# A change to a kernel

A Trainium2 kernel in raw Bass. Each change is traced through the code before it is run; then its result is given, and at the end why.

## The inputs

From the reference program:

~~~python
D_MODEL = 1024
BATCH = 1
SEQ = 256
DEPTH = 4
CTX_LEN = 256
GRID_W = 64
N_MIXERS = 3
WIDTH = D_MODEL
POOL_WINDOWS = (2, 4, 8, 16)
N_POOL_GROUPS = 4
POOL_GROUP = WIDTH // N_POOL_GROUPS
HEAD_DIM = 64
N_HEADS = WIDTH // HEAD_DIM
WIN_ROWS_MAX = 8
WIN_COLS = 16
CONV_WIDTH = 3
EPS = 1e-6
N_POOL_LAYERS = (DEPTH + 2) // 3
N_NA_LAYERS = (DEPTH + 1) // 3
N_CONV_LAYERS = DEPTH // 3
DEPTH_2 = 2
CHUNK = 64
D_HEAD = 64
QBLOCK = 128
ROPE_THETA = 10000.0
A_HEADS = 4
A_DV = 2 * D_HEAD
B_HEADS = 8
B_LOOKBACK = 8
B_BAND = (B_LOOKBACK + 1) * CHUNK
B_MAX_REL = 256
B_REL_SIZE = CHUNK + B_MAX_REL
C_HEADS = 4
C_DV = 2 * D_HEAD
N_BRANCH = 3
D_FF = 2816
A_QK = A_HEADS * 2 * D_HEAD
A_V = A_HEADS * A_DV
B_QKV = B_HEADS * D_HEAD
C_QK = C_HEADS * D_HEAD
C_V = C_HEADS * C_DV
SPLITS = (A_QK, A_QK, A_V, B_QKV, B_QKV, B_QKV, C_QK, C_QK, C_V, C_V, N_BRANCH * D_MODEL)
IN_COLS = sum(SPLITS)
_drawn_inputs = setup_inputs
def setup_inputs(seed=0):
    out = dict(first_inputs(seed))
    for name, value in second_inputs(seed + 1).items():
        if name != "x":
            out[name + "_2"] = value
    return out
def setup_inputs(seed=0):
    import zlib
    import numpy as np
    out = dict(_drawn_inputs(seed))
    spreads = {}
    factors = {'norm_g': 2.746,
     'na_rpb': 8.0,
     'conv_db': 8.0,
     'ffn1_norm_2': 3.905,
     'a_q_norm_2': 7.157,
     'a_k_norm_2': 6.998,
     'a_lambda_k1_2': 3.426,
     'a_subln_2': 13.165,
     'b_q_norm_2': 8.0,
     'b_k_norm_2': 8.0,
     'c_out_norm_2': 6.845,
     'ffn2_norm_2': 3.981,
     'b_rel_bias_2': 3.465}
    for name, (base, spread) in spreads.items():
        noise = np.random.default_rng([zlib.crc32(name.encode()), seed]).standard_normal(out[name].shape)
        drawn = base * np.exp(spread * noise) if base else spread * noise
        out[name] = __import__('jax').numpy.asarray(drawn.astype(out[name].dtype))
    for name, factor in factors.items():
        out[name] = (out[name] * factor).astype(out[name].dtype)
    return out
~~~

## The kernel

This version passes the check below. Parts that the changes do not touch are left out, as marked.

~~~python
from contextlib import ExitStack
import concourse.bass as bass
from concourse import mybir
F32 = mybir.dt.float32
F32R = mybir.dt.float32r
ALU = mybir.AluOpType
ACT = mybir.ActivationFunctionType
AX = mybir.AxisListType
P = 128
D = 1024
SEQ = 256
NT = SEQ // P
KC = D // P
EPS = 1e-6
DEPTH = 4
HD = 64
GRID_W = 64
# ... lines 18 to 20 left out
LAYERS = 2
FF = 2816
# ... lines 23 to 28 left out
SLOTS = 8
SLOT = 1024
# ... lines 31 to 42 left out
C_COND, C_FFN1, C_MIX, C_FFN2, C_PSCALE, C_DW, C_DB, C_ADAB, C_NORMG = 0, 16, 32, 48, 64, 80, 104, 112, 208
NCOL = 240
# ... lines 45 to 49 left out
POOL_REACH = max(POOL_WINDOWS) // 2
# ... lines 51 to 64 left out
MIX_TURNS = ((AK, 4), (AK + 256, 6), (AQ, 0), (AQ + 256, 2), (BK, 12), (BK + 256, 14), (BQ, 8), (BQ + 256, 10), (CK, 18), (CQ, 16))
# ... lines 66 to 70 left out
MIX_Y = {1: (41, 4, 8, 12), 0: (45, 6, 0, 4), 2: (49, 4, 16, 20)}
# ... lines 72 to 93 left out
    def one(self, what):
        self.n += 1
        self.marks[self.name, what] = self.n
        return 1
    def count(self, what):
        return self.marks.get((self.name, what), 1)
def on(base, step, i):
    return base if i is None else i * step + base
def free(ap, dims, at=0):
    return bass.AP(ap.tensor, ap.offset + at, [list(ap.ap[0])] + [list(d) for d in dims])
def program(nc, I, out, marks):
# ... lines 105 to 108 left out
    with ExitStack() as ctx:
# ... lines 110 to 114 left out
        w_hi = sb("w_hi", [P, SLOTS, SLOT], F32R)
        w_lo = nc.alloc_sbuf_tensor_at("w_lo", [P, SLOTS, SLOT], F32R, offset=nc.lookup_mloc(raw).addr)
        act_rows = sb("act_rows", [P, 2 * KC + 24, SEQ])
        full = sb("full", [P, 2048])
        x_res = sb("x_res", [P, NT, D])
# ... lines 120 to 122 left out
        ident = sb("ident", [P, P])
        diag_mask = sb("diag_mask", [P, 2 * P])
        na_mask = sb("na_mask", [P, SEQ])
        cols = sb("cols", [P, NCOL])
# ... lines 127 to 140 left out
        xt_hi, xt_lo = ([act_rows_r[:, (2 * s + low) * KC:(2 * s + low + 1) * KC, :] for s in range(2)] for low in range(2))
        qt, qk_hi = act_rows[:, 2 * KC:2 * KC + 24, :], act_rows_r[:, 2 * KC:2 * KC + 24, :]
        proj_r = nc.alloc_sbuf_tensor_at("proj_r", [P, NT * IN_COLS], F32R, offset=nc.lookup_mloc(proj).addr)
        ps = ctx.enter_context(nc.psum_tensor("ps", [P, 8, 512], F32))
# ... lines 145 to 150 left out
        group_used = sem("group_used")
# ... lines 152 to 158 left out
        final_gain_in = sem("final_gain_in")
# ... lines 160 to 162 left out
        pe_done, act_done, dve_done = sem("pe_done"), sem("act_done"), sem("dve_done")
        pe_s, act_s, dve_s, part_s = (Signal(x, n, marks) for x, n in ((pe_done, "pe"), (act_done, "act"), (dve_done, "dve"), (ada_part, "part")))
# ... lines 165 to 174 left out
        def ada_sum(a, c, dims, at=0):
# ... lines 176 to 200 left out
        def na_rows_of(u, dims, at=0):
# ... lines 202 to 205 left out
        def map_squares(i, dims, at=0):
            return free(proj[:, 0:1], dims, GATES + 1024 + (i % 2) * 768 + at)
        def map_turned(i, dims, at=0, rows=slice(0, P)):
# ... lines 209 to 223 left out
        def hidden_buffer(j):
            return (1, 0, 1)[j // 4]
# ... lines 226 to 244 left out
        def both_streams(chunk, low=False):
# ... lines 246 to 257 left out
        def x_made(engine, stage, t, nb):
            if t == 1:
                engine.wait_ge(acc_free[(B0[stage] + nb) % 2], reads(B0[stage] + nb))
            else:
                engine.wait_ge(dve_done, dve_s.count(("x", stage, t, nb)))
        def head_rope(m, half=None):
            at, n = ((0, HD) if half is None else (NT * HD + half * 32, 32))
            return free(qt[:, 0:1, 0:1], [[HD, NT], [0, 8], [1, n]], 20 * SEQ + m * 256 + at)
        def plain_rope(half=None):
# ... lines 267 to 272 left out
        def pj(col, n, width, t=None, at=0, p0=0, p1=P):
            base = proj[p0:p1, 0:1]
            if t is None:
                return free(base, [[width, NT], [1, n]], at + col)
            return free(base, [[1, n]], at + t * width + col)
        block = ctx.enter_context(nc.Block())
        @block.sync
        def _(sp):
            sent = [0]
            def send(src, dst_shape, i=None):
                g = sent[0]
                slot, prev = g % SLOTS, g - SLOTS
                if prev >= 0:
                    sp.wait_ge(group_used, on(prev + 1, 8, i))
                dst = free(raw[:, slot, 0:1], dst_shape)
                sp.dma_start(dst, src).then_inc(raw_in[slot], 16)
                sent[0] += 1
            def ada_weights(a, some=range(4)):
                v = I["ada_w"][ADA_ORDER[a] // ADA_COLS].rearrange("(c p) n -> p c n", p=P)
                for k in some:
                    before = a - 2 if a <= ADA_PAIRED else a - 1
                    if before >= 0:
                        sp.wait_ge(ada_used, 4 * before + k + 1)
# ... lines 296 to 304 left out
            def keep_map(l, i):
                sp.wait_ge(dve_done, dve_s.count(("map_t", l, i)))
                if maps_before(l, i):
                    sp.wait_ge(maps_in[i % 2], 64 * maps_before(l, i))
                sp.dma_start(map_rows[i % 2], map_squares(i, [[1, 768]])).then_inc(maps_kept[i % 2], 16)
            def place_map(l, i):
                sp.wait_ge(maps_kept[i % 2], 16 * (maps_before(l, i) + 1))
                sp.wait_ge(pe_done, pe_s.count(("ao", l, i - 2)))
                for kq in range(4):
                    src = bass.AP(map_rows.tensor, i % 2 * P * 768 + 192 * kq, [[768, 32], [32 * 768, 4], [1, 192]])
                    sp.dma_start(map_turned(i, [[192, 4], [1, 192]], 0, slice(32 * kq, 32 * kq + 32)), src).then_inc(maps_in[i % 2], 16)
            def narrow(w, blocks, nw, stage=None, prev=None, order=None, layer=None):
                v = w.rearrange("(c p) n -> p c n", p=P)
                def groups(n0, n, i=None):
                    for j in range(n * 4):
                        b = on(n0 + j // 4, 2, i)
                        c = (j % 4) * 2
                        send(v[:, c:c + 2, bass.ds(b * nw, nw)], [[nw, 2], [1, nw]], i)
                if stage:
                    for g in range(4 * blocks):
                        b, c = order[g // 4] if order else g // 4, (g % 4) * 2
                        send(v[:, c:c + 2, b * nw:(b + 1) * nw], [[nw, 2], [1, nw]])
                        if stage == "p0_in" and g == 1:
                            sp.dma_start(free(proj[:, 0:1], [[D, NT], [1, D]], CTX_RES),
                                         I["ctx"].rearrange("a (t p) d -> p (a t) d", p=P)).then_inc(ctx_in, 16)
                            ada_weights(2)
                            ada_weights(3)
                        if g == 7 and prev:
                            for nb in range(2):
                                x_made(sp, prev, 1, nb)
                            if prev == "p0_out":
                                sp.wait_ge(scratch_in, 16)
                                load_bias(0)
                                load_bias(1)
                        if stage == "na_in" and g == 16:
                            keep_gates(1)
                        for a in ada_sent(stage, g):
                            ada_weights(a)
                        if layer is not None:
                            for i in range(MIX_B, MIX_SOFT):
                                if g == SLOTS + MAP_PLACED[i]:
                                    place_map(layer, i)
                                if g == SLOTS + MAP_KEPT[i]:
                                    keep_map(layer, i)
                    return
                if blocks >= 4:
                    with sp.Fori(0, blocks // 2) as i:
# ... lines 352 to 355 left out
            def wide(w, chunks):
                k = chunks // 8
                if k > 1:
                    with sp.Fori(0, k) as i:
                        for j in range(8):
                            send(w[bass.ds(i * 1024 + j * P, P), :], [[1, D]], i)
# ... lines 362 to 367 left out
            def send_table(dst, src):
                sp.dma_start(dst, src).then_inc(table_in, 16)
            def tables_of(l, part):
# ... lines 371 to 376 left out
                if part == 1:
# ... lines 378 to 380 left out
                    if l == 0:
                        sp.wait_ge(rel_in, 16 * 2 * LAYERS)
# ... lines 383 to 389 left out
            def keep_rel(l):
                for o, n in ((0, REL_ROW), (REL_ROW, REL_PITCH - REL_ROW)):
                    sp.dma_start(rel_rows[l, :, o:o + n], bass.AP(I["rel"].tensor, l * REL_ROW, [[0, P], [1, n]])).then_inc(rel_in, 16)
            def keep_gates(l):
                sp.wait_ge(dve_done, dve_s.count(("gate_cols", l)))
# ... lines 395 to 397 left out
            def gate_rows(l, slots, free_at):
                sp.wait_ge(gate_kept, gates_kept(l))
                sp.wait_ge(ada_used, free_at)
                for s, (where, o) in enumerate(slots):
                    sp.dma_start(free(where[:, 0:1], [[P, KC], [1, P]], o),
                                 bass.AP(gate_scratch.tensor, 2 * D * l + P * s, [[0, P], [2 * P, KC], [1, P]])).then_inc(gate_in[s], 16)
# ... lines 404 to 413 left out
            sp.wait_ge(param_in, 16 * PARAMS)
# ... lines 415 to 417 left out
            for j in range(8):
                if j < 6:
                    sp.wait_ge(dve_done, dve_s.count(("na_l", 2 * j + 1)))
# ... lines 421 to 453 left out
            for t, nb in ((0, 0), (0, 1), (1, 0)):
                half = slice(nb * 512, (nb + 1) * 512)
                x_made(sp, last_sum, t, nb)
                sp.dma_start(tile_rows[:, t, half], x_res[:, t, half]).then_inc(out_done, 16)
            quarter = slice(512, 768)
            sp.wait_ge(dve_done, dve_s.count(("last_quarter", 0)))
            sp.dma_start(tile_rows[:, 1, quarter], x_res[:, 1, quarter]).then_inc(out_done, 16)
            sp.wait_ge(out_done, 80)
        @block.gpsimd
        def _(pool):
# ... lines 464 to 473 left out
            first = G0["na_in"] + 24
# ... lines 475 to 489 left out
        def _(act):
            parts = [0]
            def split(n, i=None):
                for _ in range(n):
                    s = parts[0]
                    g = s
                    if g >= GROUPS:
                        return
                    act.wait_ge(raw_in[g % SLOTS], on(16 * (g // SLOTS + 1), 16, i))
                    act.activation(w_hi[:, g % SLOTS, :], raw[:, g % SLOTS, :],
                                   ACT.Copy).then_inc(hi_done, 1)
                    parts[0] += 1
# ... lines 502 to 511 left out
            act.wait_ge(dve_done, dve_s.count("cols"))
            act.activation(free(cond[:, 0:1, 0:1], [[1, 2], [32, KC]]), free(cols[:, 0:1], [[8, 2], [1, 8]], C_COND), ACT.Silu).then_inc(act_done, act_s.one("cond"))
# ... lines 514 to 536 left out
            def rows_normed(key, t):
                act.wait_ge(dve_done, dve_s.count(("rinv", key, t)))
                act.activation(pj(t * D, D, D, t=0), stream(t), ACT.Copy, scale=rstat[:, t:t + 1]).then_inc(act_done, act_s.one(("xn", key, t)))
# ... lines 540 to 633 left out
                        load(free(qt[:, 0:1, 0:1], [[1, D]]), bass.AP(I["final_g"].tensor, 0, [[0, P], [1, D]]), final_gain_in)
# ... lines 635 to 763 left out
            def ffn(name, l):
                stage = f"{name}_in{l}"
                g, b = G0[stage], B0[stage]
                late = (name, l) == ("f1", 0)
                def pair(n, i=None, ahead=0):
                    split(4 - ahead, i)
                    act.wait_ge(group_used, on(g + 8 * n + 3 + 1, 8, i))
                    rows = pj(0, FF, FF)[:, :, bass.ds(on(n * 512, 512, i), 512)]
                    if late:
                        for t in range(NT):
                            last = act.activation(rows[:, t], ps[:, 2 * (b % 2) + t, :], ACT.Silu, scale=rstat[:, t:t + 1])
                    else:
                        last = act.activation(rows, ps[:, 2 * (b % 2):2 * (b % 2) + 2, :], ACT.Silu)
                    last.then_inc(acc_free[b % 2], 1)
                    split(4, i)
                key = f"{name}h{l}"
                def high_of_hidden(j):
                    act.wait_ge(dve_done, dve_s.count(("tp", key, j // 2)))
                    if j >= 8:
                        act.wait_ge(group_used, G0[f"{name}_down{l}"] + 2 * (j - 8) + 1 + 1)
                    elif j >= 4:
                        act.wait_ge(group_used, end_of(stage) + 1)
                    act.activation(xt_hi[hidden_buffer(j)][:, 2 * (j % 4):2 * (j % 4) + 2, :], ps[:, 4 + j % 4, :].rearrange(
                        "p (c n) -> p c n", c=2), ACT.Copy).then_inc(act_done, act_s.one(("xhi", key, 0, j)))
                if late:
                    act.wait_ge(dve_done, dve_s.count(("rinv", "f10", 1)))
                pair(0, ahead=1 if late else 0)
                with act.Fori(0, FF_PAIRS - 2) as i:
                    pair(1, i)
                parts[0] += 8 * (FF_PAIRS - 3)
                pair(FF_PAIRS - 1)
                for j in range(4):
                    split(1)
                    high_of_hidden(j)
                act.wait_ge(group_used, end_of(stage) + 1)
                if late:
                    for t in range(NT):
                        last = act.activation(pj(FF_PAIRS * 512, FF_REST, FF)[:, t], ps[:, 2 * (b % 2) + t, 0:FF_REST], ACT.Silu,
                                              scale=rstat[:, t:t + 1])
                else:
                    last = act.activation(pj(FF_PAIRS * 512, FF_REST, FF), ps[:, 2 * (b % 2):2 * (b % 2) + 2, 0:FF_REST], ACT.Silu)
# ... lines 805 to 809 left out
            def mix(l):
# ... lines 811 to 814 left out
                def square(n):
# ... lines 816 to 818 left out
                    act.activation(pj(MIX_SCRATCH + 512, 512, IN_COLS), pair_of(n),
                                   ACT.Square).then_inc(act_done, act_s.one(("hsq", l, n)))
                def root(n):
                    act.wait_ge(dve_done, dve_s.count(("hss", l, n)))
                    c = MIX_STAT[n]
                    act.activation(rstat[:, c:c + 16], stat[:, c:c + 16], ACT.Sqrt, bias=eps[:],
                                   scale=1.0 / HD).then_inc(act_done, act_s.one(("hrms", l, n)))
                def turned(k):
                    act.wait_ge(pe_done, pe_s.count(("tp", f"q{l}", 0, k)))
                    chunk = MIX_TURNS[k][1]
                    act.activation(qt[:, chunk:chunk + 2, :], ps[:, 4 + k % 2, :].rearrange("p (c n) -> p c n", c=2),
                                   ACT.Copy, scale=0.125 if k >= 2 else 1.0).then_inc(act_done, act_s.one(("qt", l, k)))
                def evicted(n, how):
                    act.wait_ge(group_used, g + 4 * n + 4)
                    act.activation(pj(MIX_ORDER[n] * 512, 512, IN_COLS), pair_of(n), how).then_inc(acc_free[(b + n) % 2], 1)
# ... lines 834 to 852 left out
                def y_high(br):
                    _, bank, hi, _ = MIX_Y[br]
# ... lines 855 to 936 left out
            load(diag_mask[:], I["diag_mask"], const_in)
            load(na_mask[:], I["na_mask"], const_in)
            load(rope[:], I["rope"], const_in)
# ... lines 940 to 947 left out
            def squares(what, t, nb, src, out, at):
                act.activation(pj(at + t * D + nb * 512, 512, D, t=0), src, ACT.Square,
                               accum_out=out).then_inc(act_done, act_s.one((what, t, nb)))
            def squares_of_x(t, nb):
                x_made(act, "p3_out", t, nb)
                squares("fin_x", t, nb, x_res[:, t, nb * 512:(nb + 1) * 512], stat[:, 2 * t + nb:2 * t + nb + 1], 2 * D)
            def squares_of_xg(t, nb):
                act.wait_ge(dve_done, dve_s.count(("xg", t, nb)))
                squares("fin_xg", t, nb, pj(t * D + nb * 512, 512, D, t=0), stat[:, 4 + 2 * t + nb:5 + 2 * t + nb], 4 * D)
            def both_roots(t):
                act.wait_ge(act_done, act_s.count(("fin_xg", t, 1)))
                act.wait_ge(dve_done, dve_s.count(("fin_b", t)))
                act.activation(rstat[:, t:t + 1], stat[:, 5 + 2 * t:6 + 2 * t], ACT.Sqrt, bias=stat[:, 12 + t:13 + t],
                               scale=1.0 / D).then_inc(act_done, act_s.one(("rms", "f10", t)))
                act.activation(rstat[:, 2 + t:3 + t], stat[:, 8 + t:9 + t], ACT.Sqrt, scale=1.0 / D).then_inc(act_done, act_s.one(("fin_r", t)))
            def highs(t, some):
                for u in some:
                    high_of_normed("f10", t, "p3_out", C_FFN1, u)
            split(4)
            squares_of_x(0, 0)
            squares_of_xg(0, 0)
            squares_of_x(0, 1)
            highs(0, (0, 1))
            highs(0, (2, 3))
            squares_of_xg(0, 1)
            squares_of_x(1, 0)
            squares_of_xg(1, 0)
            highs(1, (0, 1))
            split(1)
            highs(1, (2, 3))
            squares_of_x(1, 1)
            squares_of_xg(1, 1)
            both_roots(0)
            both_roots(1)
            for l in range(LAYERS):
                prev = f"f2_down{l - 1}" if l else "p3_out"
                if l:
                    after_half(f"f1{l}", prev, 4, C_FFN1 + 8 * l)
# ... lines 986 to 990 left out
            tile_rows, quarter = out.rearrange("a (t p) d -> p (a t) d", p=P), slice(768, 1024)
            act.wait_ge(dve_done, dve_s.count(("last_quarter", 1)))
            act.dma_start(tile_rows[:, 1, quarter], x_res[:, 1, quarter]).then_inc(out_done, 16)
        @block.tensor
        def _(pe):
# ... lines 996 to 999 left out
                    pe.wait_ge(reader.sem, reader.count(what))
            def mm3(o, t, chunk, hi, lo, start, stop, s=None):
                s, at = t // 2 if s is None else s, slice((t % 2) * P, (t % 2 + 1) * P)
                h, c = xt_hi[s][:, chunk, at], xt_lo[s][:, chunk, at]
                pe.matmul(o, h, hi, start=start, stop=False)
                pe.matmul(o, h, lo, start=False, stop=False)
                return pe.matmul(o, c, hi, start=False, stop=stop)
            def bank_of(b, t):
                return 2 * (b % 2) + t % 2 + 4 * (t // 2)
            def weights(g, i=None):
                pe.wait_ge(lo_done, on(g + 1, 8, i))
                return g % SLOTS
            def ada_products(a, bank):
                for k in range(4):
                    pe.wait_ge(ada_in[ada_place(a)][k], ada_loads(a))
                    for c in range(2):
                        m = 2 * k + c
                        for j in range(4):
                            last = pe.matmul(ps[32 * j:32 * j + 32, bank, 0:P], cond[:, m, :],
                                             free(ada_slot(k, a), [[P, 4], [1, 32]], c * 512 + 32 * j), start=m == 0, stop=m == KC - 1)
# ... lines 1020 to 1033 left out
                    pe.wait_ge(dve_done, dve_s.count(("xn", key, t)))
                turn_units(key, t, range(units_of(t)))
            def turn_units(key, t, some):
                n = KC // units_of(t)
                for u in some:
                    bank = turn_bank(key, t, u)
                    read_out(bank)
                    for c in range(n):
                        last = pe.transpose(ps[:, bank, c * P:(c + 1) * P], pj(t * D + (n * u + c) * P, P, D, t=0), ident[:])
                    last.then_inc(pe_done, pe_s.one(("tp", key, t, u)))
                    held[bank] = (dve_s, ("xt", key, t, u))
            def turn_gained(t, nb):
                turned.add(("f10", t))
                pe.wait_ge(dve_done, dve_s.count(("xg", t, nb)))
                turn_units("f10", t, (2 * nb, 2 * nb + 1))
            def first_block(stage, nw, key, tiles=(0, 1), turns={}):
                b, g, prev = B0[stage], G0[stage], stage_before(stage)
                if (key, 0) not in turned:
                    turn_tile(key, 0)
                for t in tiles:
                    x_made(pe, prev, t, 0)
                    for k in range(4):
                        if key == "f10" and t == 0 and k == 3:
# ... lines 1057 to 1064 left out
                        for c in range(2):
                            last = mm3(ps[:, bank_of(b, t), 0:nw], t, 2 * k + c, w_hi[:, s, c * nw:(c + 1) * nw],
                                       w_lo[:, s, c * nw:(c + 1) * nw], k == 0 and c == 0, k == 3 and c == 1)
                        if t == len(tiles) - 1:
                            last.then_inc(group_used, 1)
                    if key == "f10" and t == 0:
                        turn_gained(1, 1)
            def one_block(b, g, nw, tiles, i=None, ada={}, after=None, ctx_key=None, between=None):
                pe.wait_ge(acc_free[(b - 2) % 2], reads(b - 2, i))
                for k in range(4):
                    s = weights(g + k, i)
                    if k in ada and ada[k] not in ADA_SUMMED:
                        modulation(b, ada)
                    for t in tiles:
                        if after is not None and k == (0 if len(tiles) > NT else 1) and t == tiles[-2]:
                            pe.wait_ge(ada_read, after + 1)
                        if ctx_key and k == 0 and t >= 2:
                            if t == 2:
                                for held_bank in range(4, 8):
                                    read_out(held_bank)
                            pe.wait_ge(dve_done, dve_s.count(("xt", ctx_key, t, 1)))
                        for c in range(2):
                            last = mm3(ps[:, bank_of(b, t), 0:nw], t, 2 * k + c, w_hi[:, s, c * nw:(c + 1) * nw],
                                       w_lo[:, s, c * nw:(c + 1) * nw], k == 0 and c == 0, k == 3 and c == 1)
                    last.then_inc(group_used, 1)
                    if k == 1 and between is not None:
                        between()
# ... lines 1092 to 1103 left out
            def streams_product(o, weights_of, chunk, start, stop, streams):
                high, low = (both_streams(chunk), both_streams(chunk, True)) if streams > 1 else (xt_hi[0][:, chunk, :], xt_lo[0][:, chunk, :])
                pe.matmul(o, weights_of(w_hi), high, start=start, stop=False, skip_group_check=True)
                pe.matmul(o, weights_of(w_lo), high, start=False, stop=False, skip_group_check=True)
                return pe.matmul(o, weights_of(w_hi), low, start=False, stop=stop, skip_group_check=True)
            def feature_block(stage, n, streams, between={}):
                b, g, ada, before = B0[stage] + n, G0[stage] + 4 * n, ada_of(stage, n), max(ada_of(stage, n - 1).values(), default=None)
                pe.wait_ge(acc_free[b % 2], reads(b - 2))
                for k in range(4):
# ... lines 1113 to 1115 left out
                    for j in range(4):
# ... lines 1117 to 1119 left out
                        for c in range(2):
                            first = k == 0 and c == 0 and (streams > 1 or j % 2 == 0)
# ... lines 1122 to 1170 left out
            def blocks(stage, n, nw, key, tiles=(0, 1)):
                g, b = G0[stage], B0[stage]
                ada = [ada_of(stage, j) for j in range(n)]
                after = [max(ada[j].values(), default=None) for j in range(n)]
# ... lines 1175 to 1201 left out
                            if then == "f10" and t == tiles[-1] and nb == 1 and k in (k0 + 1, k0 + 2):
                                turn_gained(0, k - k0 - 1)
                            elif then and then != "f10" and t == tiles[-1] and nb == 1 and k == turn_at:
# ... lines 1205 to 1217 left out
            def turn(key, s, k, src, reader, first=0, bank=None):
# ... lines 1219 to 1226 left out
            def pool_layer(name, l, streams):
# ... lines 1228 to 1231 left out
                def pooled(k):
                    for s in range(streams):
                        bank = pooled_bank(streams, k, s)
                        read_out(bank)
                        for c in range(2):
                            for t in range(NT):
                                lo, hi = ((0, P + POOL_REACH), (P - POOL_REACH, SEQ))[t]
# ... lines 1239 to 1306 left out
            def na_scores(u):
# ... lines 1308 to 1310 left out
                for part, kc in ((0, key_chunk(hp)), (1, key_chunk(hp) + 4)):
                    for term in range(3):
                        for c in range(2):
                            rows = slice(c * HD, (c + 1) * HD)
# ... lines 1315 to 1343 left out
            def na_layer():
                g, b = G0["na_in"], B0["na_in"]
                first_block("na_in", 512, "na", turns={(1, 1): 2, (1, 2): 3})
                for j in range(1, 3):
                    one_block(b + j, g + 4 * j, 512, (0, 1, 2, 3), ada=ada_of("na_in", j),
                              after=max(ada_of("na_in", j - 1).values(), default=None), ctx_key="na" if j == 1 else None)
# ... lines 1350 to 1425 left out
            def conv_layer():
                g, b = G0["cv_in"], B0["cv_in"]
                def block(n):
                    one_block(b + n, g + 4 * n, 512, (0, 1), ada=ada_of("cv_in", n),
                              after=max(ada_of("cv_in", n - 1).values(), default=None), between=between.get(n))
# ... lines 1431 to 1433 left out
                between = {7: lambda: (turn_p(0), turn_p(1))}
# ... lines 1435 to 1439 left out
                for k in range(4):
# ... lines 1441 to 1443 left out
                    for nb in range(2):
                        if k == 0 and nb == 1:
                            pe.wait_ge(acc_free[(b + 7) % 2], reads(b + 7))
                        for t in range(NT):
                            last = mm3(ps[:, bank_of(bo + nb, t), :], t, k, w_hi[:, s, nb * 512:(nb + 1) * 512],
                                       w_lo[:, s, nb * 512:(nb + 1) * 512], k == 0, False, 1)
# ... lines 1450 to 1454 left out
            def ffn(name, l):
# ... lines 1456 to 1460 left out
                for q in range(2):
                    s = weights(gi + 2 * q + 1) - 1
                    for t in range(NT):
                        for c in range(4):
                            both = [[SLOT, 2], [1, FF_REST]]
                            last = mm3(ps[:, bank_of(bi, t), :], t, 4 * q + c, free(w_hi[:, s, :], both, c * FF_REST),
                                       free(w_lo[:, s, :], both, c * FF_REST), q == 0 and c == 0, q == 1 and c == 3)
                    last.then_inc(group_used, 2)
                def part(j, k, nb):
                    s = (g + 2 * j + k) % SLOTS
                    for t in range(NT):
                        last = mm3(ps[:, bank_of(b + nb, t), :], t, 2 * (j % 4) + k, w_hi[:, s, nb * 512:(nb + 1) * 512],
                                   w_lo[:, s, nb * 512:(nb + 1) * 512], j + k == 0, False, hidden_buffer(j))
                    if nb == 1:
                        last.then_inc(group_used, 1)
                for j in range(9):
                    pe.wait_ge(dve_done, dve_s.count(("xt", key, 0, j)))
                    if j == 0:
                        pe.wait_ge(acc_free[b % 2], reads(b - 2))
                        for nb in range(2):
# ... lines 1481 to 1491 left out
                after = f"mix{l}" if name == "f1" else f"f1{l + 1}" if l + 1 < LAYERS else None
                last_chunks(stage, key, 18, 22, (0, 1), lambda k: k % 8, after, hidden_buffer(9))
            def mix(l):
                stage = f"mix_in{l}"
                g, b = G0[stage], B0[stage]
                first_block(stage, 512, f"mix{l}")
                def group(n, k):
                    if k == 0:
                        pe.wait_ge(acc_free[(b + n - 2) % 2], reads(b + n - 2))
                    s = weights(g + 4 * n + k)
                    for t in range(NT):
                        for c in range(2):
                            last = mm3(ps[:, bank_of(b + n, t), :], t, 2 * k + c, w_hi[:, s, c * 512:(c + 1) * 512],
                                       w_lo[:, s, c * 512:(c + 1) * 512], k == 0 and c == 0, k == 3 and c == 1)
                    last.then_inc(group_used, 1)
                def turn_heads(k):
                    if k in (6, 7):
                        pe.wait_ge(acc_free[(b + 3) % 2], reads(b + 3))
                    else:
                        pe.wait_ge(dve_done, dve_s.count(("rows", l, min(k // 2, 2))))
                    turn(f"q{l}", 0, k, lambda t, c: pj(MIX_TURNS[k][0] + c * P, P, IN_COLS, t=t),
                         ((act_s if k < 4 else dve_s), ("qt", l, k)), bank=4 + k % 2)
                def scores(i):
# ... lines 1515 to 1521 left out
                    if i < MIX_SOFT:
                        q, keys = (i, 4 + i) if i < 4 else (4 + i, 8 + i)
                        parts = ((0, slice(0, P), slice(0, P)), (SEQ, slice(P, SEQ), slice(0, SEQ)))
                    else:
                        q, keys = 10 + i, 8 + i
                        parts = ((0, slice(0, P), slice(0, SEQ)), (SEQ, slice(P, SEQ), slice(P, SEQ)))
                    for o, still, moving in parts:
                        for c in range(2):
                            rows = slice(c * HD, (c + 1) * HD)
                            n = moving.stop - moving.start
                            last = pe.matmul(ps[:, 4 + c, o:o + n], qt[rows, q, still], qt[rows, keys, moving], start=True, stop=True)
# ... lines 1533 to 1588 left out
                def branch_group(j, k):
                    s = weights(gb + 2 * j + k)
                    _, _, hi, lo = MIX_Y[j % 3]
# ... lines 1592 to 1640 left out
            pe.transpose(ps[:, 4, 112:240], proj[:, P:2 * P], ident[:]).then_inc(pe_done, pe_s.one("cols"))
# ... lines 1642 to 1652 left out
        def _(dve):
# ... lines 1654 to 1661 left out
            dve.wait_ge(pe_done, pe_s.count("cols"))
            dve.tensor_copy(cols[:], ps[:, 4, 0:NCOL]).then_inc(dve_done, dve_s.one("cols"))
            dve.wait_ge(dve_done, dve_s.count("cols"))
# ... lines 1665 to 1670 left out
            def ada_block(a, bank):
# ... lines 1672 to 1680 left out
                dve.tensor_tensor(mods[:, to:to + 4, 0:n], free(ps[:, bank, 0:1], [[32, 4], [1, n]], P),
                                  free(cols[:, 0:1], [[1, 4], [0, n]], C_ADAB + to), ALU.add).then_inc(ada_read, 1)
                if a % ADA_COLS == ADA_COLS - 1:
                    gates_turned(a // ADA_COLS)
            def ada_summed(a, bank, between=None):
# ... lines 1686 to 1688 left out
                for c in range(n):
                    for m in range(KC):
                        k, half = m // 2, m % 2
# ... lines 1692 to 1729 left out
            def layer_gains(l):
                dve.wait_ge(ada_read, ADA_COLS * l + 4)
                for c in range(2 if l < 2 else 1):
                    dve.scalar_tensor_tensor(
                        out=gains[:, l, c, :], in0=mods[:, 24 * l + 8:24 * l + 16, c], scalar=1.0,
                        in1=cols[:, C_NORMG + 8 * l:C_NORMG + 8 * l + 8], op0=ALU.add, op1=ALU.mult).then_inc(dve_done, dve_s.one(("gains", l, c)))
                dve.wait_ge(dve_done, dve_s.count(("gains", l, 1 if l < 2 else 0)))
            def first_gains(half):
                dve.wait_ge(ada_read, 2 * half + 2)
                at = 4 * half
                for c in range(2):
                    dve.scalar_tensor_tensor(
                        out=gains[:, 0, c, at:at + 4], in0=mods[:, 8 + at:12 + at, c], scalar=1.0, in1=cols[:, C_NORMG + at:C_NORMG + at + 4],
                        op0=ALU.add, op1=ALU.mult).then_inc(dve_done, dve_s.one(("first_gains", half, c)))
                dve.wait_ge(dve_done, dve_s.count(("first_gains", half, 1)))
# ... lines 1745 to 1778 left out
            def low_of_tile(key, t, u, n):
                dve.wait_ge(act_done, act_s.count(("xhi", key, t, u)))
                at = (slice(None), slice(u * n, (u + 1) * n), slice((t % 2) * P, (t % 2 + 1) * P))
                dve.tensor_tensor(xt_lo[t // 2][at], ps[:, turn_bank(key, t, u), 0:n * P].rearrange("p (c n) -> p c n", c=n),
                                  xt_hi[t // 2][at].bitcast(F32), ALU.subtract).then_inc(dve_done, dve_s.one(("xt", key, t, u)))
# ... lines 1784 to 1802 left out
            def bank_of(b, t):
                return 2 * (b % 2) + t % 2 + 4 * (t // 2)
            def gated_sum(stage, key, t, nb):
# ... lines 1806 to 1809 left out
                rows, o = (bias, 2048) if key == "na" else (pt, (t // 2) * D)
                dve.tensor_tensor(v, v, rows[:, o + nb * 512:o + (nb + 1) * 512], ALU.mult).then_inc(dve_done, dve_s.one(("gated", stage, t, nb)))
# ... lines 1812 to 1861 left out
            def pool_layer(name, l, j, streams):
                g, b = G0[name + "_in"], B0[name + "_in"]
                def pooling():
# ... lines 1865 to 1868 left out
                    def rows(c, t, width):
# ... lines 1870 to 1890 left out
                def pooled_low(k):
# ... lines 1892 to 1896 left out
                    for s in range(streams):
                        dve.wait_ge(act_done, act_s.count(("xhi", name + "d", s, k)))
                        dve.tensor_tensor(xt_lo[s][:, 2 * k:2 * k + 2, :], ps[:, pooled_bank(streams, k, s), :].rearrange("p (c n) -> p c n", c=2),
                                          xt_hi[s][:, 2 * k:2 * k + 2, :].bitcast(F32), ALU.subtract).then_inc(dve_done, dve_s.one(("xt", name + "d", s, k)))
# ... lines 1901 to 1949 left out
            def na_layer():
# ... lines 1951 to 1999 left out
                def gated(k):
# ... lines 2001 to 2003 left out
                    dve.tensor_tensor(z, z, pj(k * SEQ, SEQ, NA_COLS), ALU.mult).then_inc(dve_done, dve_s.one(("na_z", k)))
# ... lines 2005 to 2046 left out
            def conv_layer():
# ... lines 2048 to 2089 left out
                def low_of_p(k):
                    dve.wait_ge(act_done, act_s.count(("xhi", "cvp", 0, k)))
                    dve.tensor_tensor(xt_lo[1][:, 2 * k:2 * k + 2, :], ps[:, CV_P_BANK[k], :].rearrange("p (c n) -> p c n", c=2),
                                      xt_hi[1][:, 2 * k:2 * k + 2, :].bitcast(F32), ALU.subtract)                       .then_inc(dve_done, dve_s.one(("xt", "cvp", 0, k)))
# ... lines 2094 to 2123 left out
            def ffn(name, l):
                stage = f"{name}_in{l}"
                g, b = G0[stage], B0[stage]
                late = (name, l) == ("f1", 0)
# ... lines 2128 to 2135 left out
                def turned(k):
# ... lines 2137 to 2141 left out
                    for i in range(4):
                        for q in range(4):
                            rows = free(proj[32 * i:32 * i + 32, 0:1], [[P, n], [FF, NT], [1, 32]], 4 * k * P + 32 * q)
# ... lines 2145 to 2147 left out
                for i in range(FF_PAIRS):
                    dve.wait_ge(group_used, g + 8 * i + 7 + 1)
                    dve.wait_ge(acc_free[b % 2], reads(b + 2 * i))
                    gated(pj(i * 512, 512, FF), 2 * ((b + 1) % 2), slice(0, 512)).then_inc(acc_free[(b + 1) % 2], 1)
                    if i < 2:
                        turned(i)
                for j in range(11):
                    if j == 2:
# ... lines 2156 to 2158 left out
                        gated(h, 2 * (b % 2), slice(FF_REST, 2 * FF_REST)).then_inc(acc_free[b % 2], 1)
# ... lines 2160 to 2168 left out
            def mix_tables(l, j):
# ... lines 2170 to 2174 left out
                if j == 2:
                    dve.wait_ge(dve_done, dve_s.count(("lam_p", l, 2)))
                    dve.tensor_reduce(lam[:, 0:2], free(qt[:, 0:1, 0:1], [[2 * HD, 2], [1, HD]], 22 * SEQ), AX.X, ALU.add).then_inc(dve_done, dve_s.one(("lam_in", l)))
# ... lines 2178 to 2192 left out
            def mix(l):
# ... lines 2194 to 2233 left out
                dve.tensor_tensor(k, k, head_rstd(0), ALU.mult).then_inc(dve_done, dve_s.one(("rows", l, 0)))
# ... lines 2235 to 2239 left out
                dve.wait_ge(dve_done, dve_s.count(("rows", l, 0)))
# ... lines 2241 to 2278 left out
                def combined(i):
# ... lines 2280 to 2283 left out
                    elif i < MIX_SOFT:
                        _, _, hi, lo = MIX_Y[1]
# ... lines 2286 to 2327 left out
                def turned(k):
                    dve.wait_ge(pe_done, pe_s.count(("tp", f"q{l}", 0, k)))
                    chunk = MIX_TURNS[k][1]
                    dve.tensor_scalar(qt[:, chunk:chunk + 2, :], ps[:, 4 + k % 2, :].rearrange("p (c n) -> p c n", c=2),
                                      mix_cols[:, 7:8] if k in (6, 7) else 1.0, None, ALU.mult).then_inc(dve_done, dve_s.one(("qt", l, k)))
                def y_low(br):
                    _, bank, hi, lo = MIX_Y[br]
# ... lines 2335 to 2444 left out
            for t in range(2 * NT):
                scaled_tile("p0", t, *modulated(0), half=1)
# ... lines 2447 to 2450 left out
            layer_gains(2)
            after_gated("cv", "na_out", "na", 2, modulated(2))
            conv_layer()
            layer_gains(3)
            after_gated("p3", "cv_out", "cv", 2, modulated(3))
            pool_layer("p3", 3, 1, 1)
            def xg(t, nb):
                dve.wait_ge(final_gain_in, 16)
                x_made(dve, "p3_out", t, nb)
                dve.tensor_tensor(pj(t * D + nb * 512, 512, D, t=0), x_res[:, t, nb * 512:(nb + 1) * 512],
                                  free(qt[:, 0:1, 0:1], [[1, 512]], nb * 512), ALU.mult).then_inc(dve_done, dve_s.one(("xg", t, nb)))
            def both_sums(t):
                dve.wait_ge(act_done, act_s.count(("fin_xg", t, 0)))
                dve.tensor_scalar(stat[:, 10 + t:11 + t], stat[:, 4 + 2 * t:5 + 2 * t], 1.0 / D, None,
                                  ALU.mult).then_inc(dve_done, dve_s.one(("fin_b0", t)))
# ... lines 2466 to 2471 left out
            def x_final(t):
                dve.wait_ge(act_done, act_s.count(("fin_r", t)))
                dve.reciprocal(rstat[:, 2 + t:3 + t], rstat[:, 2 + t:3 + t]).then_inc(dve_done, dve_s.one(("fin_r", t)))
                dve.wait_ge(dve_done, dve_s.count(("fin_r", t)))
                dve.scalar_tensor_tensor(out=x_res[:, t, :], in0=x_res[:, t, :], scalar=rstat[:, 2 + t:3 + t],
                                         in1=free(qt[:, 0:1, 0:1], [[1, D]]),
                                         op0=ALU.mult, op1=ALU.mult).then_inc(dve_done, dve_s.one(("x_final", t)))
            for nb in range(2):
                gated_sum("p3_out", "p3", 0, nb)
                xg(0, nb)
            gated_sum("p3_out", "p3", 1, 0)
            low_of_normed("f10", 0, C_FFN1)
            xg(1, 0)
            gated_sum("p3_out", "p3", 1, 1)
            xg(1, 1)
            low_of_normed("f10", 1, C_FFN1)
            both_sums(0)
            both_sums(1)
            root_inverted("f10", 0)
            root_inverted("f10", 1)
            dve.wait_ge(dve_done, dve_s.count(("rinv", "f10", 1)))
            x_final(0)
            x_final(1)
            for l in range(LAYERS):
                if l:
                    after_half(f"f1{l}", f"f2_down{l - 1}", 0.5, C_FFN1 + 8 * l)
# ... lines 2498 to 2504 left out
            for q in range(2):
                sum_made(dve, last_sum, 1, 1)
                r = x_res[:, 1, 512 + 256 * q:512 + 256 * (q + 1)]
                dve.scalar_tensor_tensor(out=r, in0=ps[:, bank_of(B0[last_sum] + 1, 1), 256 * q:256 * (q + 1)], scalar=0.5, in1=r,
                                         op0=ALU.mult, op1=ALU.add).then_inc(dve_done, dve_s.one(("last_quarter", q)))
PARAMS = 11
USED = ("x", "c", "ctx", "c_ctx", "norm_g", "ada_w", "ada_b", "pool_w_in", "pool_w_grp", "pool_scale", "pool_w_out", "na_w_in",
        "na_rpb", "na_w_out", "conv_w_in", "conv_dw", "conv_db", "conv_w_out", "final_g", "ffn1_norm_2", "ffn1_w_gate_2",
# ... lines 2513 to 2515 left out
def tables(np):
    t = np.arange(SEQ)
    bands = np.zeros((P, 4, NT, SEQ), np.float32)
    for k, w in enumerate(POOL_WINDOWS):
        lo, hi = np.clip(t - w // 2, 0, SEQ), np.clip(t + w // 2, 0, SEQ)
# ... lines 2521 to 2523 left out
    first = np.clip(c[:P, None] - 8, 0, GRID_W - 16)
# ... lines 2525 to 2555 left out
~~~

## The check

Each version is built for the chip and then run in the instruction-level simulator with its race detector on. The run must end, and the outputs must be finite and agree with the reference within bounds. A version can fail by a data race, a semaphore race, a deadlock, NaN or inf, wrong values, a read of memory that it has not written, or a refusal by the build. The simulator fills memory that was never written with NaN and refuses most reads of bytes that still belong to an earlier tile.

## Change 1, to the kernel above

~~~diff
--- before.py
+++ after.py
@@ -1004,6 +1004,14 @@
                 pe.matmul(o, h, hi, start=start, stop=False)
                 pe.matmul(o, h, lo, start=False, stop=False)
                 return pe.matmul(o, c, hi, start=False, stop=stop)
+            def mm3_halves(outs, chunk, hi, lo, start, stop, s=0):
+                for x, w, first, end in ((xt_hi, hi, start, False), (xt_hi, lo, False, False), (xt_lo, hi, False, stop)):
+                    for turn in range(2):
+                        for half in range(2):
+                            t, rows = half ^ turn, slice(HD * half, HD * half + HD)
+                            last = pe.matmul(outs[t], x[s][rows, chunk, t * P:(t + 1) * P], w[rows], start=first and turn == 0,
+                                             stop=end and turn == 1)
+                return last
             def bank_of(b, t):
                 return 2 * (b % 2) + t % 2 + 4 * (t // 2)
             def weights(g, i=None):
@@ -1075,6 +1083,14 @@
                     s = weights(g + k, i)
                     if k in ada and ada[k] not in ADA_SUMMED:
                         modulation(b, ada)
+                    if len(tiles) == NT and after is None:
+                        for c in range(2):
+                            last = mm3_halves([ps[:, bank_of(b, t), 0:nw] for t in tiles], 2 * k + c, w_hi[:, s, c * nw:(c + 1) * nw],
+                                              w_lo[:, s, c * nw:(c + 1) * nw], k == 0 and c == 0, k == 3 and c == 1)
+                        last.then_inc(group_used, 1)
+                        if k == 1 and between is not None:
+                            between()
+                        continue
                     for t in tiles:
                         if after is not None and k == (0 if len(tiles) > NT else 1) and t == tiles[-2]:
                             pe.wait_ge(ada_read, after + 1)
@@ -1468,9 +1484,8 @@
                     last.then_inc(group_used, 2)
                 def part(j, k, nb):
                     s = (g + 2 * j + k) % SLOTS
-                    for t in range(NT):
-                        last = mm3(ps[:, bank_of(b + nb, t), :], t, 2 * (j % 4) + k, w_hi[:, s, nb * 512:(nb + 1) * 512],
-                                   w_lo[:, s, nb * 512:(nb + 1) * 512], j + k == 0, False, hidden_buffer(j))
+                    last = mm3_halves([ps[:, bank_of(b + nb, t), :] for t in range(NT)], 2 * (j % 4) + k, w_hi[:, s, nb * 512:(nb + 1) * 512],
+                                      w_lo[:, s, nb * 512:(nb + 1) * 512], j + k == 0, False, hidden_buffer(j))
                     if nb == 1:
                         last.then_inc(group_used, 1)
                 for j in range(9):
@@ -1499,10 +1514,9 @@
                     if k == 0:
                         pe.wait_ge(acc_free[(b + n - 2) % 2], reads(b + n - 2))
                     s = weights(g + 4 * n + k)
-                    for t in range(NT):
-                        for c in range(2):
-                            last = mm3(ps[:, bank_of(b + n, t), :], t, 2 * k + c, w_hi[:, s, c * 512:(c + 1) * 512],
-                                       w_lo[:, s, c * 512:(c + 1) * 512], k == 0 and c == 0, k == 3 and c == 1)
+                    for c in range(2):
+                        last = mm3_halves([ps[:, bank_of(b + n, t), :] for t in range(NT)], 2 * k + c, w_hi[:, s, c * 512:(c + 1) * 512],
+                                          w_lo[:, s, c * 512:(c + 1) * 512], k == 0 and c == 0, k == 3 and c == 1)
                     last.then_inc(group_used, 1)
                 def turn_heads(k):
                     if k in (6, 7):
~~~

### Trace

1. Hunks in the diff's order.
 - Hunk 1 adds `mm3_halves`. It splits each product of `mm3` over two partition halves, rows 0:64 and 64:128, and covers two token tiles in one call through `outs`.
 - Hunk 2 gives `one_block` a path for two tiles with `after is None`. It touches banks `bank_of(b, t)`, slot `s`, `group_used` and the `between` call.
 - Hunk 3 changes `part` in the tensor engine's `ffn`, with buffer `hidden_buffer(j)`.
 - Hunk 4 changes `group(n, k)` in `mix`.
 - No SBUF or PSUM tensor and no semaphore is added.

2. Operand shapes. `x[s][rows, chunk, t * P:(t + 1) * P]` is 64 partitions by 128 columns. `w[rows]` slices the view `w_hi[:, s, ...]` to the same 64 partitions, with up to 512 columns. Both start at partition 0 or both at partition 64, so each matmul is a row tile of 64. The Trainium skill's tensor engine page allows start partitions of 0, 32, 64 and 96, taken from where the operands start. The output is 128 partitions by at most 512 fp32, which is one bank. The passing `scores` also issues 64-row products with `qt[rows, q, still]`. Operand legality holds.

3. Is the sum complete? For a call with start true, the twelve matmuls run as follows.
 - Product hi·hi, turn 0: half 0 gives t = 0 ^ 0 = 0 with start true; half 1 gives t = 1 ^ 0 = 1 with start true.
 - Product hi·hi, turn 1: half 0 gives t = 1 with start false; half 1 gives t = 0 with start false.
 - Product hi·lo repeats the four pairs (half, t) = (0,0), (1,1), (0,1), (1,0) with start false.
 - Product lo·hi repeats them again, and `end` equals `stop`, set only on turn 1.
 Each tile gets both halves of all three products. Each bank is opened once, by its first writer, and closed once, by its last. The `first_mm` clear is per bank, and the two tiles lie in different banks, so neither clears the other.

4. Trip values in the accumulation. In `group`, k=0, c=0 starts and k=3, c=1 stops; k=1 and k=2 neither start nor stop. In `part`, j=0, k=0 starts and nothing stops, as before. In `one_block` the flags are the same expressions as in the removed-path `mm3`. Values agree apart from fp32 summation order.

5. Which stationary buffer? `mm3` uses `t // 2` when `s` is not given, so tiles 0 and 1 use buffer 0. `mm3_halves` has `s=0`, and `x[s][..., t * P:(t + 1) * P]` matches `(t % 2) * P` for t in 0 and 1. `part` passes `hidden_buffer(j)` as the last argument, which binds to `s`. If a caller gave tiles (2, 3) the buffer would be wrong, but the printed callers give `(0, 1)` or four tiles. This closes on `def blocks(stage, n, nw, key, tiles=(0, 1))` and the conv call.

6. Waits and increments in `one_block`. The new path follows `s = weights(g + k, i)` and the `modulation` call, so `lo_done` is still waited on. The skipped `pe.wait_ge(ada_read, after + 1)` applies only when `after is not None`. The skipped `ctx_key` branch needs t >= 2. `last.then_inc(group_used, 1)` fires once per k, and `between()` still runs at k == 1. Counts are unchanged: four per block. The `continue` skips nothing else in the printed body.

7. Does the one increment cover all earlier matmuls? The last issued is half 1, tile 0. The tensor engine page states that matmuls complete in program order even across row tiles, so the increment covers the slot's reads and both banks. This holds.

8. Do two row tiles meet in one PSUM bank? Take `group(n, 0)` with b + n even, so tile 0 is bank 0 and tile 1 is bank 1.
 - M1: rows 0:64, bank 0. M2: rows 64:128, bank 1.
 - M3: rows 0:64, bank 1. M4: rows 64:128, bank 0.
 - M5: rows 0:64, bank 0. M6: rows 64:128, bank 1.
 M1 and M2 may overlap, and they use different banks. M2 and M3 are neighbours, from different row tiles, into bank 1. M4 and M5 are neighbours, from different row tiles, into bank 0.

9. Does anything separate M2 from M3? No wait stands between them: the body of the three loops contains only `pe.matmul`. Row tiles run concurrently with starts about 4 ns apart on a 512-column stream. M3 needs rows 0:64, which M1 frees slightly before M2 finishes rows 64:128. M3 can therefore begin writing bank 1 while M2 still writes it. The PSUM page states that different row tiles may not access one bank at the same time, that software must synchronise them, and that a collision was measured as error 1004.

10. Does program order close it? The order of starts and ends keeps M3 after M2 at each edge, but it does not make M3's start wait for M2's end. All 128 output partitions are shared, so all four quadrants are common. The swap through `half ^ turn` protects only pairs inside one turn and creates the clash at each turn edge. The pattern repeats in every call: M6/M7, M8/M9, and across calls M12 of one chunk against M1 of the next, both on bank 0.

11. Contrast with printed code. `scores` writes `ps[:, 4 + c, o:o + n]`, where row half c always has bank 4+c, so its two row tiles never share a bank. `ada_products` puts several outputs in one bank, but at partitions `32 * j`, which are column tiles over all rows. The full-height `mm3` uses all row groups and so has no second row tile. The new helper is the only printed place with two row tiles on one bank.

12. Remaining places. `part` for nb=0 and nb=1 uses the bank pairs of b and b+1; inside each pair the same turn-edge clash occurs. Readers of the banks still wait on `group_used` or `pe_done`, directly or through another engine, so vector and scalar accesses remain ordered.

13. Weighing. Arithmetic, indices, flags and semaphore counts close. The open fault is unsynchronised writes by two row tiles to one bank, on nearly every `mm3_halves` call, met first in the first two-tile `one_block` to run. Whether the simulator's detector models row-tile overlap, rather than treating the engine as serial, is not visible; if it does not, the version would pass. The forecast is a PSUM bank conflict, with a substantial chance of a pass.

Verdict before the run: it fails with a data race (chance of passing: 45 in 100).

### Result

The version failed with a data race.

~~~text
PsumBankConflict: PSUM bank conflict (core 0): PE WRITE(ps) and the earlier PE WRITE(ps) both use PSUM bank 3, partitions 0-31, and nothing orders them: the earlier instruction is PE instruction #2204 and engine PE is only synchronized with PE instructions through #2172. PSUM collision: two Tensor Engine matmuls from different row tiles (stationary operands at SBUF partitions 64 and 0, tiling mode 64x128) write the same PSUM bank quadrant (partitions 0-127 and 0-127) without ordering. The PE array runs different row tiles of one tiling mode concurrently; on trn2 this is NRT error 1004 (PSUM_COLLISION) at 4 or more fp32 columns per matmul and silently wrong sums at 1-2 columns.
Prior Instruction I-7121 :  PE Matmult out=[dt.float32@ps_set+1536:[[4096, 128], [1, 512]]] in=[dt.float32r@w_hi_set+530432:[[8192, 64], [1, 512]], dt.float32r@act_rows_r_50_set+655488:[[10240, 64], [1, 128]]] start_tensor_calc=True stop_tensor_calc=False tile_size=(64, 128) tile_position=(64, 0) 
Current Instruction I-7122 :  PE Matmult out=[dt.float32@ps_set+1536:[[4096, 128], [1, 512]]] in=[dt.float32r@w_hi_set+6144:[[8192, 64], [1, 512]], dt.float32r@act_rows_r_50_set+128:[[10240, 64], [1, 128]]] start_tensor_calc=False stop_tensor_calc=False tile_size=(64, 128) tile_position=(0, 0) 
~~~

## Trying a fix

Step 9 already found this fault. Bank 3 is `bank_of(b, 1)` for odd b: I-7121 (rows 64:128, `start_tensor_calc=True`) is its M2 and I-7122 (rows 0:64, False) its M3. A repair needs a completion wait or an explicit drain wherever a bank changes row tile between the half-height matmuls, at chunk and call edges too.

~~~diff
--- before.py
+++ after.py
@@ -150,4 +150,5 @@
         lo_done = sem("lo_done")
         group_used = sem("group_used")
+        half_done = [sem(f"half_done{j}") for j in range(17)]
         acc_free = [sem("acc_free0"), sem("acc_free1")]
         param_in, x_in, ctx_in, const_in = sem("param_in"), sem("x_in"), sem("ctx_in"), sem("const_in")
@@ -1005,11 +1006,20 @@
                 pe.matmul(o, h, lo, start=False, stop=False)
                 return pe.matmul(o, c, hi, start=False, stop=stop)
-            def mm3_halves(outs, chunk, hi, lo, start, stop, s=0):
-                for x, w, first, end in ((xt_hi, hi, start, False), (xt_hi, lo, False, False), (xt_lo, hi, False, stop)):
-                    for turn in range(2):
-                        for half in range(2):
-                            t, rows = half ^ turn, slice(HD * half, HD * half + HD)
-                            last = pe.matmul(outs[t], x[s][rows, chunk, t * P:(t + 1) * P], w[rows], start=first and turn == 0,
-                                             stop=end and turn == 1)
+            switches, looped = [0], [0]
+            def mm3_halves(outs, products, start, stop, s=0, first=0, signal=None):
+                for turn in (first, 1 - first):
+                    for c, (chunk, hi, lo) in enumerate(products):
+                        for term, (x, w) in enumerate(((xt_hi, hi), (xt_hi, lo), (xt_lo, hi))):
+                            opens = start and turn == first and c == 0 and term == 0
+                            ends = stop and turn != first and c == len(products) - 1 and term == 2
+                            for half in range(2):
+                                t, rows = half ^ turn, slice(HD * half, HD * half + HD)
+                                last = pe.matmul(outs[t], x[s][rows, chunk, t * P:(t + 1) * P], w[rows], start=opens, stop=ends)
+                    if turn == first:
+                        if signal is None:
+                            switches[0] += 1
+                            signal = (half_done[0], switches[0])
+                        last.then_inc(signal[0], 1)
+                        pe.wait_ge(signal[0], signal[1])
                 return last
             def bank_of(b, t):
@@ -1085,7 +1095,10 @@
                         modulation(b, ada)
                     if len(tiles) == NT and after is None:
-                        for c in range(2):
-                            last = mm3_halves([ps[:, bank_of(b, t), 0:nw] for t in tiles], 2 * k + c, w_hi[:, s, c * nw:(c + 1) * nw],
-                                              w_lo[:, s, c * nw:(c + 1) * nw], k == 0 and c == 0, k == 3 and c == 1)
+                        if k == 0 and i is not None:
+                            looped[0] += 1
+                        signal = None if i is None else (half_done[looped[0]], on(k + 1, 4, i))
+                        last = mm3_halves([ps[:, bank_of(b, t), 0:nw] for t in tiles],
+                                          [(2 * k + c, w_hi[:, s, c * nw:(c + 1) * nw], w_lo[:, s, c * nw:(c + 1) * nw]) for c in range(2)],
+                                          k == 0, k == 3, first=k % 2, signal=signal)
                         last.then_inc(group_used, 1)
                         if k == 1 and between is not None:
@@ -1485,6 +1498,7 @@
                 def part(j, k, nb):
                     s = (g + 2 * j + k) % SLOTS
-                    last = mm3_halves([ps[:, bank_of(b + nb, t), :] for t in range(NT)], 2 * (j % 4) + k, w_hi[:, s, nb * 512:(nb + 1) * 512],
-                                      w_lo[:, s, nb * 512:(nb + 1) * 512], j + k == 0, False, hidden_buffer(j))
+                    last = mm3_halves([ps[:, bank_of(b + nb, t), :] for t in range(NT)],
+                                      [(2 * (j % 4) + k, w_hi[:, s, nb * 512:(nb + 1) * 512], w_lo[:, s, nb * 512:(nb + 1) * 512])],
+                                      j + k == 0, False, hidden_buffer(j), first=k)
                     if nb == 1:
                         last.then_inc(group_used, 1)
@@ -1515,7 +1529,7 @@
                         pe.wait_ge(acc_free[(b + n - 2) % 2], reads(b + n - 2))
                     s = weights(g + 4 * n + k)
-                    for c in range(2):
-                        last = mm3_halves([ps[:, bank_of(b + n, t), :] for t in range(NT)], 2 * k + c, w_hi[:, s, c * 512:(c + 1) * 512],
-                                          w_lo[:, s, c * 512:(c + 1) * 512], k == 0 and c == 0, k == 3 and c == 1)
+                    last = mm3_halves([ps[:, bank_of(b + n, t), :] for t in range(NT)],
+                                      [(2 * k + c, w_hi[:, s, c * 512:(c + 1) * 512], w_lo[:, s, c * 512:(c + 1) * 512]) for c in range(2)],
+                                      k == 0, k == 3, first=k % 2)
                     last.then_inc(group_used, 1)
                 def turn_heads(k):
~~~

Each call now changes row tile once, behind a wait on the completion of its first turn, and `first` alternates so that the next call on the same banks starts with the pairing that ended the last. The risks are 17 more semaphores, looped `one_block` calls that likely start at i = 0 and number at most 16, and the passage from 64-row tiles to the full-height matmuls of `last_chunks` on the banks of `part`. These leave a moderate chance. Chance of passing: 66 in 100.

The patched version passed the check.

The run confirms the ordering: `pe.wait_ge(signal[0], signal[1])` stands in each call at the one point where both banks change row tile, and the next call of a block on the same banks starts with the pairing that ended the last. Within a turn the matmuls still alternate between the two row tiles, each on its own bank, so it is each bank, not the call, that changes row tile once. The patch cures the fault and keeps the half-height products, but gives up overlap between the two turns. That a loop starts at 0 and that 17 semaphores suffice were guesses at left-out lines. The passage from `part` to `last_chunks` got no wait, and the patched version was not run on a chip.

## Why change 1 failed

The deciding rule stands in the message and on the Trainium skill's PSUM page: different row tiles may not access one bank at the same time, and software must order them. Before the change `mm3` used all 128 rows, so its products had no second row tile.

A chip is harmed too: the PSUM page measured error 1004 at four or more fp32 columns, and the message's matmuls have 512. The chip was not run.

The trace in hindsight. Steps 8 to 10 decided it, and they hold.

Step 13's "nearly every `mm3_halves` call" understates: each call holds such an edge. Its doubt whether the detector models row-tile overlap is settled: it does. Step 5's closure rests partly on `one_block` calls inside `blocks` that are left out.

The patched version shows that the split can stay when a bank changes row tile only behind a completion wait.

To carry over. When a change splits full-height matmuls into row tiles, list the matmuls in issue order with their start partition and PSUM bank, turn edges and call edges included. Two matmuls from different row tiles of one tiling mode, neighbours or not, that write one bank on a shared 32-partition quadrant need an ordering beyond issue order.
